# A change to a kernel

A Trainium2 kernel in raw Bass. Each change is traced through the code before it is run; then its result is given, and at the end why.

## The inputs

From the reference program:

~~~python
D_MODEL = 2048
BATCH = 1
SEQ = 256
DEPTH = 2
GRID_W = 64
CTX_LEN = 256
ROPE_THETA = 10000.0
Q_BLOCK = 128
LN_EPS = 1e-6
RMS_EPS = 1e-6
A_HEADS = 8
A_Q_LORA = 768
A_KV_LORA = 512
A_NOPE = 128
A_ROPE = 64
A_V = 128
A_SCALE = (A_NOPE + A_ROPE) ** -0.5
B_HEADS = 8
B_KV_HEADS = 2
B_GROUP = B_HEADS // B_KV_HEADS
B_HEAD_DIM = 128
B_SCALE = B_HEAD_DIM ** -0.5
A_WIDTH = A_HEADS * A_V
B_WIDTH = B_HEADS * B_HEAD_DIM
ATTN_WIDTH = A_WIDTH + B_WIDTH
ATTN_IN = A_Q_LORA + A_KV_LORA + A_ROPE + B_WIDTH + 2 * B_KV_HEADS * B_HEAD_DIM + ATTN_WIDTH
C_EXPAND = 2
C_WIDTH = C_EXPAND * D_MODEL
C_GROUPS = 16
C_GROUP_DIM = C_WIDTH // C_GROUPS
N_EVEN = (DEPTH + 1) // 2
N_ODD = DEPTH // 2
DEEPNORM_ALPHA = (2.0 * DEPTH) ** 0.25
DEEPNORM_BETA = (8.0 * DEPTH) ** -0.25
DEPTH_2 = 1
CHUNK = 64
D_MIX = D_MODEL
D_CONV = D_MIX // 2
D_SSM = D_MIX - D_CONV
CONV_WIDTH = 31
SSM_GROUP = 16
SSM_GROUPS = D_SSM // SSM_GROUP
SSM_STATE = 64
N_MEM = 256
MEM_HEADS = 4
EPS = 1e-6
def setup_inputs(seed=0):
    out = dict(first_inputs(seed))
    for name, value in second_inputs(seed + 1).items():
        if name != "x":
            out[name + "_2"] = value
    return out
def setup_inputs(seed=0):
    import zlib
    import numpy as np
    out = dict(_drawn_inputs(seed))
    spreads = {}
    factors = {'ctx': 7.685,
     'c_ctx': 4.068,
     'ada_b': 8.0,
     'ln_b': 3.04,
     'wq_b': 7.668,
     'q_lora_norm': 8.0,
     'kv_lora_norm': 8.0,
     'wkv_b': 3.464,
     'q_norm_b': 8.0,
     'k_norm_b': 8.0,
     'conv_ln_b_2': 4.048,
     'ssm_lam_re_2': 64.0,
     'norm_mem_g_2': 8.0,
     'mem_norm_g_2': 6.256,
     'norm_ffn_g_2': 8.0,
     'peer_w_q_2': 2.935,
     'peer_keys_2': 2.911,
     'peer_u_2': 3.246,
     'peer_v_2': 2.948}
    for name, (base, spread) in spreads.items():
        noise = np.random.default_rng([zlib.crc32(name.encode()), seed]).standard_normal(out[name].shape)
        drawn = base * np.exp(spread * noise) if base else spread * noise
        out[name] = __import__('jax').numpy.asarray(drawn.astype(out[name].dtype))
    for name, factor in factors.items():
        out[name] = (out[name] * factor).astype(out[name].dtype)
    return out
~~~

## The kernel

This version passes the check below. Parts that the changes do not touch are left out, as marked.

~~~python
from contextlib import ExitStack
import numpy as np
import concourse.bass as bass
from concourse import mybir
F32 = mybir.dt.float32
U32 = mybir.dt.uint32
ACT = mybir.ActivationFunctionType
ALU = mybir.AluOpType
AX_X = mybir.AxisListType.X
P = 128
D = 2048
KD = D // P
SEQ = 256
NT = SEQ // P
EPS = 1e-6
ALPHA = (2.0 * 2) ** 0.25
Q_LORA, KV_LORA, ROPE_A, HEADS, HD = 768, 512, 64, 8, 128
# ... lines 18 to 20 left out
C_WIDTH, C_GROUPS, C_DIM = 4096, 16, 256
D_CONV, TAPS = 1024, 31
# ... lines 23 to 28 stand in the diff
SLOT = 4096
RING = 4
ARENA = 30 * 1024
LOWEST = -3.0e38
# ... lines 33 to 41 left out
class Engine:
    def __init__(self, eng, sem):
        self.eng, self.sem, self.count, self.seen = eng, sem, 0, {}
    def wait(self, *marks):
        for m in marks:
            if m is None:
                continue
            if isinstance(m, list):
                self.wait(*m)
                continue
            sem, value = m
            if self.seen.get(sem.name, 0) < value:
                self.eng.wait_ge(sem, value)
                self.seen[sem.name] = value
    def done(self, ins):
        self.count += 1
        ins.then_inc(self.sem, 1)
        return (self.sem, self.count)
    def last(self):
        return (self.sem, self.count) if self.count else None
class DmaSem:
    def __init__(self, sem):
        self.sem, self.count = sem, 0
    def done(self, ins):
        self.count += 16
        ins.then_inc(self.sem, 16)
        return (self.sem, self.count)
class Banks:
    def __init__(self, banks):
        self.banks, self.free, self.at = banks, [None] * len(banks), 0
    def take(self):
        i = self.at
        self.at = (i + 1) % len(self.banks)
        return i
class Core:
    def __init__(self, nc, ctx):
        self.nc, self.ctx = nc, ctx
        self.PE = Engine(nc.tensor, self.sem("pe_done"))
        self.V = Engine(nc.vector, self.sem("dve_done"))
        self.A = Engine(nc.scalar, self.sem("act_done"))
        self.G = Engine(nc.gpsimd, self.sem("pool_done"))
        self.S = Engine(nc.sync, self.sem("sp_done"))
        self.ring = self.sb("ring", [P, RING, SLOT])
        self.ring_sems = [DmaSem(self.sem(f"ring_slot{i}")) for i in range(RING)]
        self.ring_free = [None] * RING
        self.ring_at = 0
        self.ring_held = [False] * RING
        self.arena = self.sb("arena", [P, ARENA])
# ... lines 90 to 95 stand in the diff
        return self.ctx.enter_context(self.nc.sbuf_tensor(name, shape, dt))
    def ps(self, name):
        return self.ctx.enter_context(self.nc.psum_tensor(name, [P, 512], F32))
    def at(self, first, *shape):
        n = 1
        for s in shape:
            n *= s
        assert first + n <= ARENA, (first, shape)
        ap = self.arena[:, first:first + n]
        if len(shape) == 2:
            return ap.rearrange("p (a b) -> p a b", a=shape[0])
# ... lines 107 to 115 stand in the diff
        n = 1
        for s in shape:
            n *= s
        ap = self.ring[:, i, 0:n]
        if len(shape) == 2:
            ap = ap.rearrange("p (a b) -> p a b", a=shape[0])
        self.S.wait(after)
        return ap, self.ring_sems[i].done(self.nc.sync.dma_start(ap, src)), i
    def take_slot(self):
# ... lines 125 to 129 left out
        self.S.wait(self.ring_free[i])
        return i
    def release(self, slot, *marks):
        self.ring_free[slot] = list(marks)
        self.ring_held[slot] = False
    def evac(self, dst, src, ready, scale=None, bias=None, same=False):
        if not same:
            self.flip ^= 1
        if self.flip:
            self.V.wait(ready)
            if scale is None:
                return self.V.done(self.nc.vector.tensor_copy(dst, src))
            if bias is None:
                return self.V.done(self.nc.vector.tensor_scalar(dst, src, scale, None, ALU.mult))
            return self.V.done(self.nc.vector.tensor_scalar(dst, src, scale, bias, ALU.mult, ALU.add))
        self.A.wait(ready)
        if scale is None:
            return self.A.done(self.nc.scalar.copy(dst, src))
        if bias is None:
            return self.A.done(self.nc.scalar.activation(dst, src, ACT.Identity, scale=scale))
        return self.A.done(self.nc.scalar.activation(dst, src, ACT.Identity, bias=bias, scale=scale))
    def linear_rows(self, W, n0, n1, lhs, tiles, lhs_ready, evac, kc=8):
        nc, PE = self.nc, self.PE
        K = W.shape[0] // P
        PE.wait(lhs_ready)
        for n in range(n0, n1, 512):
            w = min(512, n1 - n)
            ids = [self.lin.take() for _ in tiles]
            for i in ids:
                PE.wait(self.lin.free[i])
            for c in range(0, K, kc):
                wt, arrived, slot = self.load(
                    W[c * P:(c + kc) * P, n:n + w].rearrange("(k p) n -> p k n", p=P), kc, w)
                PE.wait(arrived)
                for i, t in zip(ids, tiles):
                    for k in range(kc):
                        mm = nc.tensor.matmul(self.lin.banks[i][:, 0:w], lhs(c + k, t), wt[:, k, :],
                                              start=(c + k == 0), stop=(c + k == K - 1))
                    mark = PE.done(mm)
# ... lines 169 to 174 stand in the diff
        per = min(4, 512 // R)
        PE.wait(rhs_ready)
        for n in range(n0, n1, 512):
            w = min(512, n1 - n)
            nj = w // P
            ids = [self.lin.take() for _ in range(0, nj, per)]
            for i in ids:
                PE.wait(self.lin.free[i])
            for c in range(0, K, kc):
                wt, arrived, slot = self.load(
                    W[c * P:(c + kc) * P, n:n + w].rearrange("(k p) n -> p k n", p=P), kc, w)
                PE.wait(arrived)
                for j in range(nj):
                    i = ids[j // per]
                    out = self.lin.banks[i][:, (j % per) * R:(j % per + 1) * R]
                    for k in range(kc):
                        mm = nc.tensor.matmul(out, wt[:, k, j * P:(j + 1) * P], rhs(c + k),
                                              start=(c + k == 0 and j % per == 0), stop=(c + k == K - 1),
                                              skip_group_check=True)
                    if j % per == per - 1 or j == nj - 1:
                        mark = PE.done(mm)
                        if c + kc == K:
                            j0 = j - j % per
# ... lines 198 to 203 stand in the diff
        kk = max(1, 4 // nt)
        for k0 in range(0, nk, kk):
            i = self.aux.take()
            PE.wait(self.aux.free[i])
            ks = range(k0, min(nk, k0 + kk))
            for k in ks:
                for t in range(nt):
                    a = src(k, t)
                    f = a.shape[1]
                    mm = nc.tensor.transpose(
# ... lines 214 to 223 left out
    def rstd(self, dst, src, ready, mul, tmp):
        nc, V, A = self.nc, self.V, self.A
        v, s = tmp
        V.wait(ready)
# ... lines 228 to 231 left out
        V.wait(V.done(nc.vector.reciprocal(dst, s)))
        V.wait(V.done(nc.vector.tensor_tensor(s, dst, dst, ALU.mult)))
        V.wait(V.done(nc.vector.tensor_tensor(s, s, v, ALU.mult)))
        V.wait(V.done(nc.vector.tensor_scalar(s, s, -0.5, 1.5, ALU.mult, ALU.add)))
# ... lines 236 to 238 left out
    def layer_norm_rows(self, src, dst, ready):
        nc, V = self.nc, self.V
        V.wait(ready)
# ... lines 242 to 253 left out
    def rms_rows(self, src, dst, ready, junk):
        nc, V, A = self.nc, self.V, self.A
        A.wait(ready, V.last())
# ... lines 257 to 265 left out
    def spread_column(self, col, dst, ready):
        nc, PE, V = self.nc, self.PE, self.V
        for b in range(4):
            i = self.aux.take()
            V.wait(ready, PE.last())
# ... lines 271 to 274 left out
            mm = nc.tensor.matmul(self.aux.banks[i][:, :], self.ones[:, :],
# ... lines 276 to 281 left out
    def col(self, name, j=None):
        a, w = COLS[name]
        return self.colpack[:, a:a + w] if j is None else self.colpack[:, a + j:a + j + 1]
def constants(c, I):
    nc = c.nc
    c.ident = c.sb("ident", [P, P])
    c.ones = c.sb("ones", [P, P])
    c.diag = c.sb("diag", [P, 4, P])
    c.colpack = c.sb("colpack_sb", [P, NCOLS])
    c.rope = c.sb("rope_sb", [P, NT, 192])
    c.bn = c.sb("bn", [P, NT, 4, 6])
# ... lines 293 to 298 stand in the diff
                     (c.rope, I["rope"])):
        m = s.done(nc.sync.dma_start(dst[:], src))
    for e in (c.PE, c.V, c.A, c.G):
        e.wait(m)
def softmax_rows(c, psum, ready, scale, prob, n, tmp):
    nc, V, A = c.nc, c.V, c.A
    V.wait(ready)
    V.wait(V.done(nc.vector.tensor_reduce(tmp[:, 0:1], psum, AX_X, ALU.max)))
    m = V.done(nc.vector.tensor_scalar(tmp[:, 1:2], tmp[:, 0:1], -scale, None, ALU.mult))
    A.wait(m)
    m = A.done(nc.scalar.activation(prob, psum, ACT.Exp, bias=tmp[:, 1:2], scale=scale, accum_out=tmp[:, 2:3]))
# ... lines 310 to 368 stand in the diff
        m = V.done(ins)
        V.wait(m)
        return m
    vt = nc.vector.tensor_tensor
    vs = nc.vector.tensor_scalar
    A.wait(A.done(nc.scalar.activation(dt, c.col("log_dt"), ACT.Exp)))
# ... lines 375 to 408 left out
    v(vt(t1, li, li, ALU.mult))
    v(vt(t0, t0, t1, ALU.add))
# ... lines 411 to 454 stand in the diff
    x1, x2 = xe[:, :, :, 0], xe[:, :, :, 1]
    C = cos.unsqueeze(1).broadcast_to([P, heads, half])
    S = sin.unsqueeze(1).broadcast_to([P, heads, half])
# ... lines 458 to 462 left out
    V.wait(V.done(nc.vector.tensor_tensor(t[3], x2, C, ALU.mult)))
# ... lines 464 to 467 left out
def post_norm(c, H, gate_row, g_slot, m_g, base_ready):
    nc, V = c.nc, c.V
    m = c.layer_norm_rows(lambda t: H[:, t, :], lambda t: H[:, t, :], base_ready)
    gb, arrived, slot = g_slot
    V.wait(arrived, m)
# ... lines 473 to 486 left out
def stage_attention(c, I):
    nc, PE, V, A = c.nc, c.PE, c.V, c.A
    K1 = 1024
# ... lines 490 to 502 left out
    kbT = c.at(base + 8704, KV_HEADS, 2 * SEQ)
    kpeT = c.at(base + 9728, 2 * SEQ)
# ... lines 505 to 517 stand in the diff
        c.release(slot, PE.last())
    W = I["w_in_attn"][0]
# ... lines 520 to 536 left out
    junk = qa[:, 0, 0:1024]
    A.wait(m_z)
    V.wait(m_z, m_qn)
    for t in range(NT):
        A.wait(A.done(nc.scalar.activation(junk[:, 0:Q_LORA], cq[:, t, :], ACT.Square, accum_out=c.st[:, 24 + t:25 + t])))
    for t in range(4):
        A.wait(A.done(nc.scalar.activation(junk[:, 0:KV_LORA], ckv[:, t, :], ACT.Square, accum_out=c.st[:, 28 + t:29 + t])))
# ... lines 544 to 551 left out
    sq = qa[:, 1, 0:1024].rearrange("p (h d) -> p h d", h=8)
    V.wait(m_low)
    for t in range(NT):
        x = qb[:, t, :].rearrange("p (h d) -> p h d", h=8)
        V.wait(V.done(nc.vector.tensor_tensor(sq, x, x, ALU.mult)))
        V.wait(V.done(nc.vector.tensor_reduce(ss[:, 0, t * 8:t * 8 + 8], sq, AX_X, ALU.add)))
    for t in range(4):
        x = kb[:, t, :].rearrange("p (h d) -> p h d", h=2)
        V.wait(V.done(nc.vector.tensor_tensor(sq[:, 0:2, :], x, x, ALU.mult)))
# ... lines 561 to 563 left out
    tmp = qa.rearrange("p a b -> p (a b)")
    for t in range(4):
        parts = [(kb, KV_HEADS, 1, 16 + t * 2)] + ([(qb, HEADS, 0, t * 8)] if t < NT else [])
        for x, heads, g, at in parts:
            r = ss[:, 1, at:at + heads]
            xv = x[:, t, :].rearrange("p (h d) -> p h d", h=heads)
            V.wait(V.done(nc.vector.tensor_tensor(xv, xv, r.unsqueeze(2).broadcast_to([P, heads, HD]), ALU.mult)))
            V.wait(V.done(nc.vector.tensor_tensor(xv, xv, qn[:, g, :].unsqueeze(1).broadcast_to([P, heads, HD]), ALU.mult)))
# ... lines 572 to 595 left out
    Wkv = I["wkv_b"][0]
    for half in range(2):
        wt, arrived, slot = c.load(Wkv[:, half * 1024:(half + 1) * 1024].rearrange("(k p) n -> p k n", p=P), 4, 1024)
# ... lines 599 to 617 left out
    tmp = c.diag[:, :, :].rearrange("p a b -> p (a b)")
# ... lines 619 to 647 left out
        marks = []
# ... lines 649 to 654 left out
    def mix(h, m_p):
# ... lines 656 to 670 left out
        for k in range(4):
            v = va[:, k, h * HD:(h + 1) * HD] if h < HEADS else vb[:, k, (h - HEADS) // 4 * HD:((h - HEADS) // 4 + 1) * HD]
            mm = nc.tensor.matmul(c.aux.banks[i][:, 0:SEQ], v, probT[:, h % 2, k, :], start=(k == 0), stop=(k == 3))
# ... lines 674 to 676 left out
        c.aux.free[i] = [V.done(nc.vector.tensor_tensor(gT[:, h, :], gT[:, h, :], c.aux.banks[i][:, 0:SEQ], ALU.mult))]
# ... lines 678 to 683 left out
    c.barrier()
    return gT
# ... lines 686 to 695 stand in the diff
                                              in1=u, op0=ALU.mult, op1=ALU.add))
        return [m]
    c.linear_rows(W, 0, D, lhs, range(NT), lhs_ready, evac, kc=kc)
    V.wait(V.last())
    return V.last()
def stage_attention_out(c, I, gT):
# ... lines 702 to 709 stand in the diff
                       H, x, [arrived, m_gate])
    c.release(slot, m)
    post_norm(c, H, gate_row, load_gb(c, I, 0), None, m)
    return H
def stage_fourier(c, I, H):
    nc, PE, V, A = c.nc, c.PE, c.V, c.A
    K1 = 1024
# ... lines 717 to 719 left out
    yT = c.at(20 * K1, C_WIDTH // P, SEQ)
# ... lines 721 to 728 stand in the diff
    W = I["w_in_fourier"][0]
    c.linear_rows(W, 0, C_WIDTH, lambda k, t: hT[:, k, t * P:(t + 1) * P], range(NT), m_h,
                  lambda t, n, w, ps, r: [c.evac(u[:, t, n:n + w], ps, r)])
    m_u = [V.last(), A.last()]
    def evac_gate(j, cnt, ps, ready):
        A.wait(ready)
# ... lines 735 to 737 left out
    c.barrier()
    AB = c.at(4 * K1, 2, 2, 512)
    ab_read = [None, None]
    PE.wait(m_dft, m_u)
    for g in range(C_GROUPS):
        par = g % 2
        marks = []
        for ch in range(2):
# ... lines 746 to 756 left out
        PE.wait(marks)
# ... lines 758 to 771 left out
        c.aux.free[i] = [V.done(nc.vector.tensor_tensor(y, y, c.aux.banks[i][:, :].rearrange("p (a b) -> p a b", b=SEQ), ALU.mult))]
    m_y = V.last()
    c.barrier()
# ... lines 775 to 778 left out
    c.barrier()
def column_sums(c, x, nk, square, ready, tmp):
    nc, PE, G = c.nc, c.PE, c.G
    i = c.aux.take()
    if square:
        G.wait(ready)
        ready = G.done(nc.gpsimd.tensor_tensor(tmp, x, x, ALU.mult))
        x = tmp
    PE.wait(ready, c.aux.free[i])
    for k in range(nk):
        mm = nc.tensor.matmul(c.aux.banks[i][:, 0:SEQ], c.ones[:, :], x[:, k, :], start=(k == 0), stop=(k == nk - 1))
    return i, PE.done(mm)
def stage_mixer(c, I, dr, H):
    nc, PE, V, A, G = c.nc, c.PE, c.V, c.A, c.G
    K1 = 1024
# ... lines 794 to 799 left out
    hn = c.at(13 * K1, NT, D)
# ... lines 801 to 807 left out
    W = I["w_in_2"][0]
# ... lines 809 to 816 left out
    c.linear_cols(W, 0, D_CONV, rhs, SEQ, m_h, to(aT))
# ... lines 818 to 824 stand in the diff
    tabs, arrived, slot_t = c.load(I["s5_b"].rearrange("(k p) n -> p k n", p=P), 8, 256)
    m_tab = arrived
# ... lines 827 to 833 stand in the diff
    x = c.at(o, 2, S_TILES, 32)
    V.done(nc.vector.tensor_tensor(CK[:, 0], C[:, 0], kr, ALU.mult))
    V.done(nc.vector.tensor_tensor(x[:, 0], C[:, 1], ki, ALU.mult))
    V.done(nc.vector.tensor_tensor(CK[:, 1], C[:, 0], ki, ALU.mult))
    V.wait(V.done(nc.vector.tensor_tensor(x[:, 1], C[:, 1], kr, ALU.mult)))
    V.done(nc.vector.tensor_tensor(CK[:, 0], CK[:, 0], x[:, 0], ALU.subtract))
# ... lines 840 to 846 stand in the diff
        i = c.aux.take()
        PE.wait(c.aux.free[i])
        for tap in range(TAPS):
            q = tap % 4
            A.wait(dg_read[q])
            m = A.done(nc.scalar.activation(dg[:, q, :], c.ident[:, :], ACT.Copy,
                                            scale=c.col("conv_w", k * TAPS + tap)))
            PE.wait(m)
            mm = nc.tensor.matmul(c.aux.banks[i][:, 0:SEQ], dg[:, q, :], cpad[:, k, tap:tap + SEQ],
# ... lines 856 to 858 left out
        c.aux.free[i] = [A.done(nc.scalar.activation(convT[:, k, :], c.aux.banks[i][:, 0:SEQ], ACT.Identity,
                                                     bias=c.col("conv_b", k)))]
    states_read = None
    pool_done = None
    for bt in range(S_TILES // S_BATCH):
        E, m_e, slot_e = c.load(dr["phase"][bt], 2 * S_BATCH, SEQ, after=c.phases_stored)
        V.wait(m_e, states_read, pool_done)
        G.wait(m_e, states_read)
        for jj in range(S_BATCH):
# ... lines 868 to 886 left out
            V.wait(V.done(nc.vector.tensor_tensor(b[:, jj, :], tc[:, 1, :], ts[:, 0, :], ALU.subtract)))
# ... lines 888 to 892 left out
        G.wait(m)
        G.done(nc.gpsimd.tensor_tensor(t3, t1, sinv, ALU.mult))
        G.wait(G.done(nc.gpsimd.tensor_tensor(t4, t2, cosv, ALU.mult)))
# ... lines 896 to 903 left out
        for cc in range(S_BATCH // 4):
            i = c.aux.take()
            PE.wait(c.aux.free[i], m_re, m_im)
            for q in range(4):
# ... lines 908 to 911 left out
                mm = nc.tensor.matmul(out, CK[:, 1, j, :], t3[:, jj, :], start=False, stop=True)
# ... lines 913 to 915 left out
            m = V.done(nc.vector.scalar_tensor_tensor(out=ysT[:, k, :], in0=uT[:, k, :], scalar=c.col("ssm_d", k),
                                                      in1=c.aux.banks[i][:, 0:SEQ], op0=ALU.mult, op1=ALU.add))
            c.aux.free[i] = [m]
# ... lines 919 to 925 stand in the diff
    cen = c.at(o + 6 * K1, NC, SEQ)
# ... lines 927 to 939 left out
    c.aux.free[i] = [V.last()]
# ... lines 941 to 943 left out
    c.aux.free[i] = [V.last()]
    V.wait(V.done(nc.vector.tensor_tensor(cen, cen, spread(stat[:, 1, :]), ALU.mult)))
    A.wait(V.last())
    for k in range(NC):
        m = A.done(nc.scalar.activation(convT[:, k, :], cen[:, k, :], ACT.Silu, bias=c.col("conv_ln_b", k),
                                        scale=c.col("conv_ln_g", k)))
    V.wait(m_sg)
    m_ys = V.done(nc.vector.tensor_tensor(ysT, zT, sg, ALU.mult))
    for x, m_x, name, tt in ((convT, m, "grp_conv", tmp), (ysT, m_ys, "grp_ssm", tmp2)):
        i, m1 = column_sums(c, x, NC, True, m_x, tt)
        c.rstd(stat[:, 1, :], c.aux.banks[i][:, 0:SEQ], m1, 1.0 / D_CONV, (stat[:, 2, :], stat[:, 3, :]))
        c.aux.free[i] = [V.last()]
# ... lines 956 to 961 left out
def add_product(c, W, lhs, ready, H):
    nc, V = c.nc, c.V
    def evac(t, n, w, ps, r):
        V.wait(r)
# ... lines 966 to 972 stand in the diff
    hn = c.at(4 * K1, NT, D)
    hT = c.at(8 * K1, KD, SEQ)
# ... lines 975 to 987 left out
    KT, m_k, slot_k = c.load(dr["memk"].rearrange("p a b -> p (a b)"), KD * SEQ, after=c.mem_kv_stored)
    KT = KT.rearrange("p (a b) -> p a b", b=SEQ)
    VV, m_v, slot_v = c.load(dr["memv"].rearrange("p a b -> p (a b)"), NT * D)
    VV = VV.rearrange("p (a b) -> p a b", b=D)
    PE.wait(m_q, m_k)
    KH = MEM_HD // P
    banks = []
# ... lines 995 to 1003 left out
    for h, (i, m) in enumerate(banks):
        marks = []
# ... lines 1006 to 1009 left out
        c.lin.free[i] = marks
# ... lines 1011 to 1018 left out
        c.aux.free[i] = [e]
        PE.wait(e, m_v)
        for j in range(KH):
# ... lines 1022 to 1025 left out
            for k in range(NT):
                mm = nc.tensor.matmul(c.aux.banks[i][:, (j % 2) * SEQ:(j % 2 + 1) * SEQ], VV[:, k, d:d + P],
# ... lines 1028 to 1031 left out
                                        c.aux.banks[i][:, :].rearrange("p (a b) -> p a b", a=2), m)]
    c.release(slot_v, PE.last())
# ... lines 1034 to 1053 stand in the diff
    K1 = 1024
    hn = c.at(4 * K1, NT, D)
    hT = c.at(8 * K1, KD, SEQ)
    qT = c.at(12 * K1, E_HEADS, SEQ)
    keys = c.at(14 * K1, E_HEADS, E_KEYS)
    m = c.rms_rows(lambda t: H[:, t, :], lambda t: hn[:, t, :], V.last(), c.at(12 * K1, D))
    A.wait(A.last())
    g_row, arrived, slot = c.load(I["norm_ffn_g_2"][0].partition_broadcast(P), D)
    V.wait(arrived)
    for t in range(NT):
        m = V.done(nc.vector.tensor_tensor(hn[:, t, :], hn[:, t, :], g_row, ALU.mult))
    V.wait(m)
    c.release(slot, m)
# ... lines 1067 to 1074 stand in the diff
    sc = c.at(15 * K1, E_HEADS * 2, E_KEYS)
    cand = c.at(17 * K1, E_HEADS, TOPK, TOPK)
# ... lines 1077 to 1087 left out
    e1 = small[:, 9, 0:E_SLOTS].rearrange("p (h k) -> p h k", h=8)
    e2 = small[:, 10, 0:E_SLOTS].rearrange("p (h k) -> p h k", h=8)
# ... lines 1090 to 1100 stand in the diff
            for sd, i in enumerate(ids):
                PE.wait(c.lin.free[i])
                r = slice(sd * E_HALF, (sd + 1) * E_HALF)
                for h in range(4):
                    mm = nc.tensor.matmul(c.lin.banks[i][:, h * E_KEYS:(h + 1) * E_KEYS],
                                          qT[r, h0 + h, t * P:(t + 1) * P], keys[r, h0 + h, :],
                                          start=True, stop=True, skip_group_check=True)
                m = PE.done(mm)
                V.wait(m)
# ... lines 1110 to 1125 stand in the diff
        V.done(nc.vector.tensor_copy(small[:, 7, 0:E_SLOTS], pi))
        V.wait(V.done(nc.vector.tensor_copy(small[:, 8, 0:E_SLOTS], pj)))
        iot = c.iota[:, :].unsqueeze(1).broadcast_to([P, TOPK, TOPK])
        for f, sd, e in ((pif, 0, e1), (pjf, 1, e2)):
            for h in range(E_HEADS):
                V.done(nc.vector.tensor_tensor(eq[:, h], f[:, h, :].unsqueeze(2).broadcast_to([P, TOPK, TOPK]), iot, ALU.is_equal))
            V.wait(V.last())
# ... lines 1133 to 1142 stand in the diff
        m = A.done(nc.scalar.activation(g[:, t, :], g[:, t, :], ACT.Exp))
        V.wait(m)
# ... lines 1145 to 1151 stand in the diff
    read = [None] * NG
    for i in range(RING):
        read[2 * i] = read[2 * i + 1] = c.ring_free[i]
# ... lines 1155 to 1163 stand in the diff
        for table in (U, VT):
            for k in range(E_SLOTS):
                q = n % NG
                n += 1
                G.wait(read[q])
                m = gsem[q].done(nc.gpsimd.indirect_dma_start(
                    bufs[q], None, table, bass.IndirectOffsetOnAxis(ap=idx[:, t, k:k + 1], axis=0)))
# ... lines 1171 to 1185 stand in the diff
                V.wait(V.done(nc.vector.tensor_tensor(act[:, t, :], act[:, t, :], g[:, t, :], ALU.mult)))
    m = c.rms_rows(lambda t: H[:, t, :], lambda t: H[:, t, :], V.last(), junk)
    V.wait(m_f)
    for t in range(NT):
        m = V.done(nc.vector.tensor_tensor(H[:, t, :], H[:, t, :], f_row, ALU.mult))
        c.S.wait(m)
        m = store.done(nc.sync.dma_start(out[0, t * P:(t + 1) * P, :], H[:, t, :]))
    c.S.wait(m)
def program(nc, I, out):
    with ExitStack() as ctx:
        dr = {
            "memk": nc.dram_tensor("mem_keys", (P, KD, SEQ), F32, kind="Internal").ap(),
# ... lines 1198 to 1213 stand in the diff
        stage_memory(c, I, dr, H)
        stage_experts(c, I, H, out)
def _columns(v):
    return np.ascontiguousarray(np.asarray(v).reshape(-1, P).T)
def kernel(**inputs):
# ... lines 1219 to 1270 left out
    in_map, I = {}, {}
    for name, a in arrays.items():
        a = _np.ascontiguousarray(a)
        in_map[f"in_{name}"] = a
        I[name] = nc.dram_tensor(f"in_{name}", a.shape, _mybir.dt.from_np(a.dtype), kind="ExternalInput").ap()
# ... lines 1276 to 1279 left out
~~~

## The check

Each version is built for the chip and then run in the instruction-level simulator with its race detector on. The run must end, and the outputs must be finite and agree with the reference within bounds. A version can fail by a data race, a semaphore race, a deadlock, NaN or inf, wrong values, a read of memory that it has not written, or a refusal by the build. The simulator fills memory that was never written with NaN and refuses most reads of bytes that still belong to an earlier tile. The race detector takes semaphore waits and drains, with what follows from them, as order. Queue order serves between TensorE's matmuls and transposes, except in the row-tile case below; on another engine it does not order a compute instruction's write after an earlier compute instruction's read, whatever the distance. It also counts as data races, when nothing orders them, two engines on one PSUM bank and 32-partition quadrant, reads included; two matmuls from different row tiles of one tiling mode into one bank and quadrant; and two Pool instructions in which different Q7 cores both read or both write the same 16 partitions, the cores being counted from each operand's start partition. A wait on an engine's compute instruction covers its earlier compute instructions. Most reads of SBUF or PSUM bytes last written under another tensor's name are refused, padding included.

## Change 1, to the kernel above

~~~diff
--- before.py
+++ after.py
@@ -23,6 +23,7 @@
 S_GROUPS, S_DIM, S_STATE = 64, 16, 64
 S_TILES = S_GROUPS * S_STATE // P
 S_BATCH = 8
+PH_TILES = 2
 MEM_HEADS, MEM_HD = 4, 512
 E_HEADS, E_KEYS, E_HALF, TOPK = 8, 128, 64, 16
 E_SLOTS = E_HEADS * TOPK
@@ -90,6 +91,16 @@
         self.lin = Banks([self.ps(f"lin{i}") for i in range(4)])
         self.aux = Banks([self.ps(f"aux{i}") for i in range(4)])
         self.flip = 0
+        self.background = []
+        self.steps = 1
+    def step(self, n=None):
+        n = self.steps if n is None else n
+        left = n or -1
+        while self.background and left:
+            if next(self.background[0], None) is None:
+                self.background.pop(0)
+            else:
+                left -= 1
     def sem(self, name):
         return self.ctx.enter_context(self.nc.semaphore(name))
     def sb(self, name, shape, dt=F32):
@@ -107,9 +118,10 @@
         if len(shape) == 3:
             return ap.rearrange("p (a b c) -> p a b c", a=shape[0], b=shape[1])
         return ap
-    def barrier(self):
-        marks = [e.last() for e in (self.PE, self.V, self.A, self.G)]
-        for e in (self.PE, self.V, self.A, self.G):
+    def barrier(self, pool=False):
+        engines = (self.PE, self.V, self.A) + ((self.G,) if pool else ())
+        marks = [e.last() for e in engines]
+        for e in engines:
             e.wait(marks)
     def load(self, src, *shape, after=None):
         i = self.take_slot()
@@ -169,6 +181,7 @@
                     if c + kc == K:
                         self.lin.free[i] = evac(t, n, w, self.lin.banks[i][:, 0:w], mark)
                 self.release(slot, mark)
+                self.step()
     def linear_cols(self, W, n0, n1, rhs, R, rhs_ready, evac, kc=8):
         nc, PE = self.nc, self.PE
         K = W.shape[0] // P
@@ -198,6 +211,7 @@
                             cnt = j - j0 + 1
                             self.lin.free[i] = evac((n - n0) // P + j0, cnt, self.lin.banks[i][:, 0:cnt * R], mark)
                 self.release(slot, mark)
+                self.step()
     def turn(self, src, dst, nk, nt, ready, gain=None, shift=None):
         nc, PE = self.nc, self.PE
         PE.wait(ready)
@@ -293,6 +307,8 @@
     c.mv = c.sb("mv", [P, NT, 2])
     c.st = c.sb("st", [P, 64])
     c.iota = c.sb("iota_sb", [P, 16])
+    c.macc = c.sb("mod_sums", [P, 2, 512])
+    c.cv = c.sb("silu_c", [P, 2, KD])
     c.mod = c.sb("mod", [P, 2, 48, 2])
     s = DmaSem(c.sem("constants"))
     for dst, src in ((c.ident, I["ident"]), (c.colpack, I["colpack"]), (c.iota, I["iota"]), (c.ones, I["ones"]),
@@ -310,59 +326,79 @@
     V.wait(m)
     V.wait(V.done(nc.vector.reciprocal(tmp[:, 3:4], tmp[:, 2:3])))
     return V.done(nc.vector.tensor_scalar(prob, prob, tmp[:, 3:4], None, ALU.mult)), m
+def modulation(c, I, layer, blocks, who):
+    nc, PE, V = c.nc, c.PE, c.V
+    W = I["ada_w"][layer]
+    reduced = None
+    for n in blocks:
+        for ch in range(2):
+            wt, arrived, slot = c.load(
+                W[ch * 8 * P:(ch + 1) * 8 * P, n:n + 512].rearrange("(k p) n -> p k n", p=P), 8, 512)
+            V.wait(arrived)
+            for k in range(8):
+                kk = ch * 8 + k
+                for w in range(who):
+                    acc, cv = c.macc[:, w, :], c.cv[:, w, kk:kk + 1]
+                    if kk == 0:
+                        V.wait(reduced)
+                        V.done(nc.vector.tensor_scalar(acc, wt[:, 0, :], cv, None, ALU.mult))
+                    else:
+                        V.wait((V.sem, V.count - who + 1))
+                        V.done(nc.vector.scalar_tensor_tensor(out=acc, in0=wt[:, k, :], scalar=cv, in1=acc,
+                                                              op0=ALU.mult, op1=ALU.add))
+            c.release(slot, V.last())
+            done = V.last()
+            yield True
+        i = c.aux.take()
+        PE.wait(done, c.aux.free[i])
+        for j in range(4):
+            for w in range(who):
+                mm = nc.tensor.matmul(c.aux.banks[i][:, j * who + w:j * who + w + 1],
+                                      c.macc[:, w, j * P:(j + 1) * P], c.ones[:, 0:1], start=True, stop=True)
+        reduced = PE.done(mm)
+        V.wait(reduced)
+        j = n // P
+        c.m_mod = V.done(nc.vector.tensor_tensor(
+            c.mod[:, layer, j:j + 4, 0:who], c.aux.banks[i][:, 0:4 * who].rearrange("p (a b) -> p a b", b=who),
+            c.col("ada_b%d" % layer)[:, j:j + 4].unsqueeze(2).broadcast_to([P, 4, who]), ALU.add))
+        if D <= n < 2 * D:
+            V.wait(c.m_mod)
+            c.m_mod = V.done(nc.vector.tensor_scalar(c.mod[:, layer, j:j + 4, 0:who], c.mod[:, layer, j:j + 4, 0:who],
+                                                     1.0, None, ALU.add))
+        c.aux.free[i] = [c.m_mod]
+        yield True
 def stage_start(c, I, dr):
     nc, PE, V, A = c.nc, c.PE, c.V, c.A
     memT = c.at(0, KD, SEQ)
     KT = c.at(4096, KD, SEQ)
     VV = c.at(8192, NT, D)
     junk = c.at(12288, D)
-    cv = c.at(16384, 2, KD)
     mem, arrived, slot = c.load(I["mem_2"][0].rearrange("(t p) d -> p t d", p=P), NT, D)
-    A.wait(arrived)
-    m_cv = A.done(nc.scalar.activation(cv, c.col("cvec").rearrange("p (a b) -> p a b", a=2), ACT.Silu))
+    V.wait(A.done(nc.scalar.activation(c.cv[:, :, :], c.col("cvec").rearrange("p (a b) -> p a b", a=2), ACT.Silu)))
     V.wait(arrived)
     m = c.rms_rows(lambda t: mem[:, t, :], lambda t: mem[:, t, :], arrived, junk)
     mT = c.turn(lambda k, t: mem[:, t, k * P:(k + 1) * P], lambda k: memT[:, k, :], KD, NT, m,
                 gain=lambda k: c.col("memn_g", k))
     c.release(slot, PE.last())
-    def evac_mod(layer):
-        def go(j, cnt, ps, ready):
-            V.wait(ready)
-            b = c.col("ada_b%d" % layer)[:, j:j + cnt].unsqueeze(2).broadcast_to([P, cnt, 2])
-            return [V.done(nc.vector.tensor_tensor(c.mod[:, layer, j:j + cnt, :],
-                                                   ps.rearrange("p (a b) -> p a b", b=2), b, ALU.add))]
-        return go
-    def ada(layer, n):
-        W = I["ada_w"][layer]
-        c.linear_cols(W, n, n + 512, lambda k: cv[:, :, k], 2, m_cv,
-                      lambda j, cnt, ps, r: evac_mod(layer)(n // P + j, cnt, ps, r))
-    blocks = [(l, n) for l in range(2) for n in range(0, 3 * D, 512)]
+    c.background = [modulation(c, I, 0, range(0, 2 * D, 512), 2), modulation(c, I, 0, range(2 * D, 3 * D, 512), 1),
+                    modulation(c, I, 1, range(0, 3 * D, 512), 1)]
+    c.steps = 2
     Wkv = I["w_kv_mem_2"][0]
-    for i in range(8):
-        for l, n in blocks[3 * i:3 * i + 3]:
-            ada(l, n)
-        n = i * 512
-        if i < 4:
-            c.linear_cols(Wkv, n, n + 512, lambda k: memT[:, k, :], SEQ, mT,
-                          lambda j, cnt, ps, r: [c.evac(KT[:, n // P + j:n // P + j + cnt, :],
-                                                        ps.rearrange("p (a b) -> p a b", b=SEQ), r)])
-        else:
-            c.linear_rows(Wkv, n, n + 512, lambda k, t: memT[:, k, t * P:(t + 1) * P], range(NT), mT,
-                          lambda t, nn, w, ps, r: [c.evac(VV[:, t, nn - D:nn - D + w], ps, r)])
-    V.wait(V.last())
-    for l in range(2):
-        m = V.done(nc.vector.tensor_scalar(c.mod[:, l, 16:32, :], c.mod[:, l, 16:32, :], 1.0, None, ALU.add))
-    V.wait(m)
-    c.m_mod = m
+    c.linear_cols(Wkv, 0, D, lambda k: memT[:, k, :], SEQ, mT,
+                  lambda j, cnt, ps, r: [c.evac(KT[:, j:j + cnt, :], ps.rearrange("p (a b) -> p a b", b=SEQ), r)])
+    c.linear_rows(Wkv, D, 2 * D, lambda k, t: memT[:, k, t * P:(t + 1) * P], range(NT), mT,
+                  lambda t, n, w, ps, r: [c.evac(VV[:, t, n - D:n - D + w], ps, r)])
     c.S.wait(V.last(), A.last())
     s = DmaSem(c.sem("mem_kv_stored"))
     s.done(nc.sync.dma_start(dr["memk"], KT))
     c.mem_kv_stored = s.done(nc.sync.dma_start(dr["memv"], VV))
+    c.steps = 1
+    c.m_shift = c.m_mod
 def stage_phases(c, I, dr):
     nc, V, A, G = c.nc, c.V, c.A, c.G
     c.rho = c.sb("rho", [P, S_TILES])
     c.kap = c.sb("kap", [P, 2, S_TILES])
-    T = c.at(16448, 10, S_TILES)
+    T = c.sb("phase_tmp", [P, 8, S_TILES])
     dt, x, th, cs, sn, t0, t1, t2 = (T[:, i, :] for i in range(8))
     lr, li = c.col("lam_re"), c.col("lam_im")
     def v(ins):
@@ -411,44 +447,47 @@
     v(nc.vector.reciprocal(t1, t0))
     v(vt(kr, kr, t1, ALU.mult))
     v(vt(ki, ki, t1, ALU.mult))
-    s = DmaSem(c.sem("phases_stored"))
-    E = c.at(17408, 2, S_BATCH, SEQ)
-    tmp = c.at(17408 + 4096, 2, S_BATCH, SEQ // 2)
+    c.phases_stored = DmaSem(c.sem("phases_stored"))
+    E = c.sb("phase", [P, 2, PH_TILES, SEQ])
+    tmp = c.sb("phase_products", [P, 2, PH_TILES, SEQ // 2])
+    c.G.wait(V.last(), A.last())
+    pt = nc.gpsimd.tensor_tensor
     stored = None
-    for b in range(S_TILES // S_BATCH):
-        lo, hi = b * S_BATCH, (b + 1) * S_BATCH
-        V.wait(stored)
-        v(nc.vector.memset(E[:, 0, :, 0:1], 1.0))
-        v(nc.vector.memset(E[:, 1, :, 0:1], 0.0))
-        v(nc.vector.tensor_copy(E[:, 0, :, 1], cs[:, lo:hi]))
-        v(nc.vector.tensor_copy(E[:, 1, :, 1], sn[:, lo:hi]))
+    def g(ins):
+        m = G.done(ins)
+        G.wait(m)
+        return m
+    for b in range(S_TILES // PH_TILES):
+        lo, hi = b * PH_TILES, (b + 1) * PH_TILES
+        G.wait(stored)
+        G.done(nc.gpsimd.memset(E[:, 0, :, 0:1], 1.0))
+        G.done(nc.gpsimd.memset(E[:, 1, :, 0:1], 0.0))
+        G.done(nc.gpsimd.tensor_copy(E[:, 0, :, 1], cs[:, lo:hi]))
+        g(nc.gpsimd.tensor_copy(E[:, 1, :, 1], sn[:, lo:hi]))
         n = 2
-        cn, sq, tt, uu = T[:, 6, 0:S_BATCH], T[:, 7, 0:S_BATCH], T[:, 8, 0:S_BATCH], T[:, 9, 0:S_BATCH]
+        cn, sq, tt, uu = t0[:, 0:PH_TILES], t0[:, 8:8 + PH_TILES], t1[:, 0:PH_TILES], t1[:, 8:8 + PH_TILES]
         while n < SEQ:
             a, d = E[:, 0, :, n - 1], E[:, 1, :, n - 1]
-            v(vt(tt, a, cs[:, lo:hi], ALU.mult))
-            v(vt(uu, d, sn[:, lo:hi], ALU.mult))
-            v(vt(cn, tt, uu, ALU.subtract))
-            v(vt(tt, a, sn[:, lo:hi], ALU.mult))
-            v(vt(uu, d, cs[:, lo:hi], ALU.mult))
-            v(vt(sq, tt, uu, ALU.add))
-            C = cn.unsqueeze(2).broadcast_to([P, S_BATCH, n])
-            S = sq.unsqueeze(2).broadcast_to([P, S_BATCH, n])
+            G.done(pt(tt, a, cs[:, lo:hi], ALU.mult))
+            g(pt(uu, d, sn[:, lo:hi], ALU.mult))
+            g(pt(cn, tt, uu, ALU.subtract))
+            G.done(pt(tt, a, sn[:, lo:hi], ALU.mult))
+            g(pt(uu, d, cs[:, lo:hi], ALU.mult))
+            g(pt(sq, tt, uu, ALU.add))
+            C = cn.unsqueeze(2).broadcast_to([P, PH_TILES, n])
+            S = sq.unsqueeze(2).broadcast_to([P, PH_TILES, n])
             e0, e1 = E[:, 0, :, 0:n], E[:, 1, :, 0:n]
             x0, x1 = tmp[:, 0, :, 0:n], tmp[:, 1, :, 0:n]
-            V.done(vt(x0, e0, C, ALU.mult))
-            v(vt(x1, e1, S, ALU.mult))
-            v(vt(E[:, 0, :, n:2 * n], x0, x1, ALU.subtract))
-            V.done(vt(x0, e0, S, ALU.mult))
-            v(vt(x1, e1, C, ALU.mult))
-            m = v(vt(E[:, 1, :, n:2 * n], x0, x1, ALU.add))
+            G.done(pt(x0, e0, C, ALU.mult))
+            g(pt(x1, e1, S, ALU.mult))
+            g(pt(E[:, 0, :, n:2 * n], x0, x1, ALU.subtract))
+            G.done(pt(x0, e0, S, ALU.mult))
+            g(pt(x1, e1, C, ALU.mult))
+            g(pt(E[:, 1, :, n:2 * n], x0, x1, ALU.add))
             n *= 2
-        G = c.G
-        G.wait(m)
-        stored = s.done(nc.gpsimd.dma_start(dr["phase"][b].rearrange("p (e x) -> p e x", e=2),
-                                            E.rearrange("p e a b -> p e (a b)")))
+        dst = dr["phase"][lo // S_BATCH].rearrange("p (e a x) -> p e a x", e=2, a=S_BATCH)
+        stored = c.phases_stored.done(nc.gpsimd.dma_start(dst[:, :, lo % S_BATCH:lo % S_BATCH + PH_TILES, :], E[:]))
     c.phases_stored = stored
-    V.wait(stored)
 def rope_rows(c, x, cos, sin, heads, half, tmp):
     nc, V = c.nc, c.V
     xe = x.rearrange("p h (f two) -> p h f two", two=2)
@@ -505,13 +544,13 @@
     qn = c.sb("qk_norm", [P, 2, HD])
     ss = c.sb("head_ss", [P, 3, 24])
     s = DmaSem(c.sem("qk_norm_loaded"))
-    s.done(nc.gpsimd.dma_start(qn[:, 0, :], I["q_norm_b"][0].partition_broadcast(P)))
-    m_qn = s.done(nc.gpsimd.dma_start(qn[:, 1, :], I["k_norm_b"][0].partition_broadcast(P)))
+    s.done(nc.scalar.dma_start(qn[:, 0, :], I["q_norm_b"][0].partition_broadcast(P)))
+    m_qn = s.done(nc.scalar.dma_start(qn[:, 1, :], I["k_norm_b"][0].partition_broadcast(P)))
     ready = []
     for w, (name, who) in enumerate((("x", 0), ("ctx", 1))):
         rows, arrived, slot = c.load(I[name][0].rearrange("(t p) d -> p t d", p=P), NT, D)
         m = c.layer_norm_rows(lambda t: rows[:, t, :], lambda t: rows[:, t, :], arrived)
-        A.wait(c.m_mod)
+        A.wait(c.m_shift)
         ready += c.turn(lambda k, t: rows[:, t, k * P:(k + 1) * P], lambda k: hT[:, k, w * SEQ:(w + 1) * SEQ],
                         KD, NT, m, gain=lambda k: c.mod[:, 0, 16 + k, who:who + 1],
                         shift=lambda k: c.mod[:, 0, k, who:who + 1])
@@ -686,10 +725,12 @@
 def gated_residual(c, W, lhs, lhs_ready, gate_row, H, x, x_ready, kc=8):
     nc, V = c.nc, c.V
     V.wait(x_ready)
+    products = c.at(6 * 1024, 2, 512)
+    turn = [0]
     def evac(t, n, w, ps, r):
         V.wait(r)
-        u = c.evac_tmp[:, c.tmp_at, :]
-        c.tmp_at ^= 1
+        u = products[:, turn[0], :]
+        turn[0] ^= 1
         m = V.done(nc.vector.tensor_tensor(u, ps, gate_row[:, n:n + w], ALU.mult))
         V.wait(m)
         m2 = V.done(nc.vector.scalar_tensor_tensor(out=H[:, t, n:n + w], in0=x[:, t, n:n + w], scalar=ALPHA,
@@ -702,8 +743,6 @@
     nc = c.nc
     H = c.at(0, NT, D)
     gate_row = c.at(4096, D)
-    c.evac_tmp = c.sb("evac_tmp", [P, 2, 512])
-    c.tmp_at = 0
     m_gate = c.spread_column(c.mod[:, 0, 32:48, 0], gate_row, c.m_mod)
     x, arrived, slot = c.load(I["x"][0].rearrange("(t p) d -> p t d", p=P), NT, D)
     m = gated_residual(c, I["w_out_attn"][0], lambda k, t: gT[:, k, t * P:(t + 1) * P], c.V.last(), gate_row,
@@ -721,8 +760,8 @@
     dft = c.at(28 * K1, NT, 512)
     ndft = c.at(29 * K1, NT, 256)
     s = DmaSem(c.sem("dft_loaded"))
-    s.done(nc.gpsimd.dma_start(dft, I["dft"].rearrange("(t p) n -> p t n", p=P)))
-    m_dft = s.done(nc.gpsimd.dma_start(ndft, I["ndft"].rearrange("(t p) n -> p t n", p=P)))
+    s.done(nc.scalar.dma_start(dft, I["dft"].rearrange("(t p) n -> p t n", p=P)))
+    m_dft = s.done(nc.scalar.dma_start(ndft, I["ndft"].rearrange("(t p) n -> p t n", p=P)))
     m = c.layer_norm_rows(lambda t: H[:, t, :], lambda t: xn[:, t, :], V.last())
     m_h = c.turn(lambda k, t: xn[:, t, k * P:(k + 1) * P], lambda k: hT[:, k, :], KD, NT, m,
                  gain=lambda k: c.mod[:, 1, 16 + k, 0:1], shift=lambda k: c.mod[:, 1, k, 0:1])
@@ -818,7 +857,7 @@
     c.linear_cols(W, D_CONV, 2 * D_CONV, rhs, SEQ, m_h, to_sigmoid)
     V.wait(V.last(), A.last())
     m_c = V.done(nc.vector.tensor_tensor(cpad[:, :, PAD:], aT, gT, ALU.mult))
-    c.barrier()
+    c.barrier(pool=True)
     o = 13 * K1
     a, b, t1, t2, t3, t4 = (c.at(o + 2 * K1 * i, S_BATCH, SEQ) for i in range(6))
     pre = c.at(o + 12 * K1, 4, 512)
@@ -827,7 +866,7 @@
     C = c.at(o + 4 * K1, 2, S_TILES, 32)
     CK = c.at(27 * K1, 2, S_TILES, 32)
     s = DmaSem(c.sem("s5_c_loaded"))
-    m_c_in = s.done(nc.gpsimd.dma_start(C.rearrange("p a b h -> p (a b h)"), I["s5_c"]))
+    m_c_in = s.done(nc.scalar.dma_start(C.rearrange("p a b h -> p (a b h)"), I["s5_c"]))
     V.wait(m_c_in)
     kr = c.kap[:, 0, :].unsqueeze(2).broadcast_to([P, S_TILES, 32])
     ki = c.kap[:, 1, :].unsqueeze(2).broadcast_to([P, S_TILES, 32])
@@ -840,7 +879,7 @@
     V.wait(V.done(nc.vector.tensor_tensor(CK[:, 1], CK[:, 1], x[:, 1], ALU.add)))
     m_ck = V.done(nc.vector.tensor_scalar(CK[:, 1], CK[:, 1], -1.0, None, ALU.mult))
     V.wait(m_ck)
-    dg = c.sb("conv_diag", [P, 4, P])
+    dg = c.diag
     dg_read = [None] * 4
     PE.wait(m_c, m_zero)
     def conv_tile(k):
@@ -919,7 +958,7 @@
         states_read = PE.last()
         conv_tile(2 * bt + 1)
     c.release(slot_t, PE.last())
-    c.barrier()
+    c.barrier(pool=True)
     zT = c.at(o, NC, SEQ)
     sg = c.at(o + 2 * K1, NC, SEQ)
     tmp = c.at(o + 4 * K1, NC, SEQ)
@@ -966,7 +1005,7 @@
         return [V.done(nc.vector.tensor_tensor(H[:, t, n:n + w], H[:, t, n:n + w], ps, ALU.add))]
     c.linear_rows(W, 0, D, lhs, range(NT), ready, evac)
     V.wait(V.last())
-    c.barrier()
+    c.barrier(pool=True)
 def stage_memory(c, I, dr, H):
     nc, PE, V, A = c.nc, c.PE, c.V, c.A
     K1 = 1024
@@ -1034,20 +1073,19 @@
     add_product(c, I["w_o_mem_2"][0], lambda k, t: oT[:, k, t * P:(t + 1) * P], [V.last(), A.last()], H)
 def top16(c, lists, vals, idx, n):
     nc, V = c.nc, c.V
-    for q in range(n):
-        V.done(nc.vector.max(vals(q)[:, 0:8], lists(q)))
-    V.wait(V.last())
-    for q in range(n):
-        V.done(nc.vector.max_index(idx(q)[:, 0:8], vals(q)[:, 0:8], lists(q)))
-    V.wait(V.last())
-    for q in range(n):
-        V.done(nc.vector.match_replace(lists(q), vals(q)[:, 0:8], lists(q), LOWEST))
-    V.wait(V.last())
-    for q in range(n):
-        V.done(nc.vector.max(vals(q)[:, 8:16], lists(q)))
-    V.wait(V.last())
-    for q in range(n):
-        V.done(nc.vector.max_index(idx(q)[:, 8:16], vals(q)[:, 8:16], lists(q)))
+    passes = (
+        lambda q: nc.vector.max(vals(q)[:, 0:8], lists(q)),
+        lambda q: nc.vector.max_index(idx(q)[:, 0:8], vals(q)[:, 0:8], lists(q)),
+        lambda q: nc.vector.match_replace(lists(q), vals(q)[:, 0:8], lists(q), LOWEST),
+        lambda q: nc.vector.max(vals(q)[:, 8:16], lists(q)),
+        lambda q: nc.vector.max_index(idx(q)[:, 8:16], vals(q)[:, 8:16], lists(q)),
+    )
+    for one in passes:
+        V.wait(V.last())
+        for q in range(n):
+            V.done(one(q))
+            if q % 4 == 3:
+                yield True
     V.wait(V.last())
 def stage_experts(c, I, H, out):
     nc, PE, V, A, G = c.nc, c.PE, c.V, c.A, c.G
@@ -1067,8 +1105,8 @@
     m_h = c.turn(lambda k, t: hn[:, t, k * P:(k + 1) * P], lambda k: hT[:, k, :], KD, NT, m)
     V.wait(A.last())
     s = DmaSem(c.sem("keys_loaded"))
-    G.wait(V.last())
-    m_keys = s.done(nc.gpsimd.dma_start(keys, I["keysT"]))
+    A.wait(V.last())
+    m_keys = s.done(nc.scalar.dma_start(keys, I["keysT"]))
     c.linear_cols(I["peer_w_q_2"][0], 0, E_HEADS * 2 * E_HALF, lambda k: hT[:, k, :], SEQ, m_h,
                   lambda j, cnt, ps, r: [c.evac(qT[:, j:j + cnt, :], ps.rearrange("p (a b) -> p a b", b=SEQ), r)])
     PE.wait(m_keys, V.last(), A.last())
@@ -1090,11 +1128,11 @@
     idxf = small[:, 11, 0:E_SLOTS]
     hsum = small[:, 12, 0:E_HEADS]
     pair = small[:, 12, 128:144]
-    g = c.sb("gates", [P, NT, E_SLOTS])
-    act = c.sb("acts", [P, NT, E_SLOTS])
-    idx = c.sb("experts", [P, NT, E_SLOTS], U32)
-    m_idx = []
-    for t in range(NT):
+    g = c.at(25 * K1, NT, E_SLOTS)
+    act = c.at(25 * K1 + 256, NT, E_SLOTS)
+    idx = c.at(25 * K1 + 512, NT, E_SLOTS).bitcast(U32)
+    m_idx = [None] * NT
+    def choose(t):
         scv = sc.rearrange("p (h s) n -> p h s n", s=2)
         for h0 in range(0, E_HEADS, 4):
             ids = [c.lin.take(), c.lin.take()]
@@ -1110,16 +1148,17 @@
                 c.lin.free[i] = [V.done(nc.vector.tensor_copy(
                     scv[:, h0:h0 + 4, sd, :], c.lin.banks[i][:, :].rearrange("p (a b) -> p a b", a=4)))]
         V.wait(V.last())
+        yield True
         i1q = i1.rearrange("p (q k) -> p q k", k=TOPK)
         v1q = small[:, 0, :].rearrange("p (q k) -> p q k", k=TOPK)
-        top16(c, lambda q: sc[:, q, :], lambda q: v1q[:, q, :], lambda q: i1q[:, q, :], 2 * E_HEADS)
+        yield from top16(c, lambda q: sc[:, q, :], lambda q: v1q[:, q, :], lambda q: i1q[:, q, :], 2 * E_HEADS)
         V.done(nc.vector.tensor_copy(small[:, 2, :], i1))
         V.wait(V.done(nc.vector.tensor_tensor(
             cand, v1[:, :, 0, :].unsqueeze(3).broadcast_to([P, E_HEADS, TOPK, TOPK]),
             v1[:, :, 1, :].unsqueeze(2).broadcast_to([P, E_HEADS, TOPK, TOPK]), ALU.add)))
         tv = top.rearrange("p (h k) -> p h k", h=8)
         pv = pos.rearrange("p (h k) -> p h k", h=8)
-        top16(c, lambda q: cand[:, q, :, :].rearrange("p a b -> p (a b)"), lambda q: tv[:, q, :],
+        yield from top16(c, lambda q: cand[:, q, :, :].rearrange("p a b -> p (a b)"), lambda q: tv[:, q, :],
               lambda q: pv[:, q, :], E_HEADS)
         V.done(nc.vector.tensor_scalar(pi, pos, 4, None, ALU.logical_shift_right))
         V.wait(V.done(nc.vector.tensor_scalar(pj, pos, 15, None, ALU.bitwise_and)))
@@ -1133,10 +1172,12 @@
             V.wait(V.done(nc.vector.tensor_tensor(
                 eq, eq, i1f[:, :, sd, :].unsqueeze(2).broadcast_to([P, E_HEADS, TOPK, TOPK]), ALU.mult)))
             V.wait(V.done(nc.vector.tensor_reduce(e, eq, AX_X, ALU.add)))
+            yield True
         V.wait(V.done(nc.vector.scalar_tensor_tensor(out=idxf, in0=small[:, 9, 0:E_SLOTS], scalar=float(E_KEYS),
                                                      in1=small[:, 10, 0:E_SLOTS], op0=ALU.mult, op1=ALU.add)))
         m = V.done(nc.vector.tensor_copy(idx[:, t, :], idxf))
-        m_idx.append(m)
+        m_idx[t] = m
+        yield True
         gt = g[:, t, :].rearrange("p (h k) -> p h k", h=8)
         m = V.done(nc.vector.tensor_tensor(gt, tv, tv[:, :, 0:1].broadcast_to([P, E_HEADS, TOPK]), ALU.subtract))
         A.wait(m)
@@ -1145,7 +1186,10 @@
         V.wait(V.done(nc.vector.tensor_reduce(hsum, gt, AX_X, ALU.add)))
         V.wait(V.done(nc.vector.reciprocal(hsum, hsum)))
         V.wait(V.done(nc.vector.tensor_tensor(gt, gt, hsum.unsqueeze(2).broadcast_to([P, E_HEADS, TOPK]), ALU.mult)))
-    c.barrier()
+    for _ in choose(0):
+        pass
+    later = choose(1)
+    c.barrier(pool=True)
     NG = 2 * RING
     bufs = [c.ring[:, i // 2, (i % 2) * D:(i % 2 + 1) * D] for i in range(NG)]
     gsem = [DmaSem(c.sem(f"gather{i}")) for i in range(NG)]
@@ -1155,9 +1199,10 @@
     junk = c.at(8 * K1, D)
     n = 0
     store = DmaSem(c.sem("out_stored"))
-    f_row = c.at(12 * K1, D)
+    f_row = c.at(10 * K1, D)
     s = DmaSem(c.sem("final_g_loaded"))
-    m_f = s.done(nc.sync.dma_start(f_row, I["final_norm_g_2"].partition_broadcast(P))) if c.S.wait(V.last(), A.last(), PE.last()) is None else None
+    c.S.wait(V.last(), A.last(), PE.last())
+    m_f = s.done(nc.sync.dma_start(f_row, I["final_norm_g_2"].partition_broadcast(P)))
     U, VT = I["peer_u_2"][0], I["peer_v_2"][0]
     for t in range(NT):
         G.wait(m_idx[t])
@@ -1171,15 +1216,18 @@
                 V.wait(m)
                 if table is U:
                     m = V.done(nc.vector.tensor_tensor_reduce(
-                        out=junk, in0=bufs[q], in1=hn[:, t, :], scale=1.0, scalar=0.0, op0=ALU.mult, op1=ALU.add,
+                        out=bufs[q], in0=bufs[q], in1=hn[:, t, :], scale=1.0, scalar=0.0, op0=ALU.mult, op1=ALU.add,
                         accum_out=act[:, t, k:k + 1]))
                 else:
+                    V.wait(V.last())
                     m = V.done(nc.vector.scalar_tensor_tensor(
                         out=H[:, t, :], in0=bufs[q], scalar=act[:, t, k:k + 1], in1=H[:, t, :],
                         op0=ALU.mult, op1=ALU.add))
                 read[q] = m
-                V.wait(m)
+                next(later, None)
             if table is U:
+                for _ in later:
+                    pass
                 A.wait(V.last())
                 m = A.done(nc.scalar.activation(act[:, t, :], act[:, t, :], ACT.Gelu_apprx_tanh))
                 V.wait(m)
@@ -1198,16 +1246,15 @@
             "memv": nc.dram_tensor("mem_values", (P, NT, D), F32, kind="Internal").ap(),
             "phase": nc.dram_tensor("phases", (S_TILES // S_BATCH, P, 2 * S_BATCH * SEQ), F32, kind="Internal").ap(),
         }
-        dr["phase"] = dr["phase"]
         c = Core(nc, ctx)
         constants(c, I)
+        stage_phases(c, I, dr)
         stage_start(c, I, dr)
         c.V.wait(c.mem_kv_stored)
         c.A.wait(c.mem_kv_stored)
-        stage_phases(c, I, dr)
-        c.barrier()
         gT = stage_attention(c, I)
         H = stage_attention_out(c, I, gT)
+        c.step(0)
         c.barrier()
         stage_fourier(c, I, H)
         stage_mixer(c, I, dr, H)
~~~

### Trace

1. Hunks in order.
- `PH_TILES = 2`; `Core.background`, `steps`, `step()`; `barrier` drops Pool unless `pool=True`.
- `linear_rows` and `linear_cols` call `step()` after each release.
- New SBUF: `macc` [P,2,512], `cv` [P,2,16].
- `modulation` is a generator over ring slots, `macc`, aux banks and `mod`; `stage_start` queues three; `m_shift` is new.
- `stage_phases` moves to Pool, with own tensors `phase_tmp`, `phase`, `phase_products`, and runs before `stage_start`.
- The `qk_norm`, `dft`, `s5_c` and `keys` DMAs move to the Activation queue.
- `gated_residual` uses arena words 6144..7167; `dg` becomes `c.diag`.
- Experts: `top16` and `choose` are generators; `g`, `act`, `idx` sit at 25K words; `f_row` is at 10K; the product goes in place into `bufs[q]`; waits move.
- `program`: the barrier before attention is gone, and `c.step(0)` is added.

2. `step`. With `n=1`, `left` is 1 and one yield makes it 0. With `n=0`, `left = -1` stays nonzero until the list is empty. A finished generator is popped without spending a step. Closed.

3. Is `macc` accumulated in order? With `who=2`, after kk=0 the two writes have counts c-1 and c. For kk=1, w=0 the wait is `V.count - who + 1` = c-1, the write of w=0. For w=1 the count is c+1 and the wait is c, the write of w=1. With `who=1` it waits on the last instruction. After a yield, foreign V instructions only raise the awaited value, and a later mark covers earlier ones. At kk=15 the release mark is `V.last()`, and PE waits for `done`.

4. Does a later generator, starting with `reduced = None`, overwrite `macc` under PE? Every block ends with `V.wait(reduced)` before its bias add, so V has already waited for the earlier generator's last PE read. Closed by that wait.

5. The reduction. `lhsT` is `macc[:, w, j*P:(j+1)*P]` and `rhs` is `ones[:, 0:1]`, giving a [128,1] column at `j*who+w`. For `who=2` that is columns 0..7, read back as (4,2). Each matmul both starts and stops. The Trainium skill (PSUM) says a start clears bits, not data, over the bank, so columns already finished survive. The bank is protected by `c.aux.free[i]` before and `c.m_mod` after. Groups left open in lin across a step are in other banks. The +1 applies for n=2048..3584, so j=16..28, which is the old 16:32.

6. Is layer 0's shift and scale ready at `m_shift`? Its generator has 8 blocks of 3 yields, 24. `linear_cols` over 0..2048 has 4*2 = 8 calls and `linear_rows` also 8; at `steps=2` that is 32 yields. The first generator finishes, and 8 yields go to the gate generator. The gate needs 12, so 4 remain. Attention's wide input projection calls `step` at least twice per 512 columns, which completes them before `spread_column` waits on `c.m_mod`. `step(0)` and the next barrier finish layer 1 before Fourier reads it. Only column 0 is read of the parts computed with `who=1`.

7. Does attention overwrite `memT` or `KT` without the barrier? The evacuations of the last V/A pair waited for the last PE marks. S executed `c.S.wait(V.last(), A.last())` before the two stores, and V and A wait for `mem_kv_stored`, value 32. Thus both writers follow PE's reads, each other's accesses and the store reads. PE's first attention work waits for their outputs. Closed.

8. Pool phases. `tt` and `uu` are issued, `g(...)` waits, `cn` reads them and waits, then `tt` is rewritten. `cn`/`sq` are `t0` columns 0..1 and 8..9; `tt`/`uu` likewise in `t1`; `cs` and `sn` are separate rows. For n=2 the source is column 1 and columns 2..3 are written; for n=16, columns 16..31; for n=128, columns 128..255, with products 128 wide, exactly `SEQ // 2`. The next pass waits for `stored` before its memsets. The last pass has lo=30: block 3, tiles 6..7. Sixteen DMAs give mark 256. Pool operands all start at partition 0, so cores own the same partitions. The skill warns that program order does not fence Pool cores; every dependent pair here also has a wait.

9. Does Pool without barriers touch arena bytes early? Its phase work uses only named tensors. The mixer's loop follows `barrier(pool=True)`, as do its tail and later stages. The lines that create `m_zero` are left out, so the engine of that memset cannot be checked. The load of phases has `after=c.phases_stored`.

10. DMAs on Activation. `qn` is a fresh tensor. `dft` and `C` follow barriers including A; `keys` has `A.wait(V.last())` after `add_product`'s barrier. Consumers wait for `m_qn`, `m_dft`, `m_c_in`, `m_keys`. These are plain fp32 copies, legal there.

11. `products` occupies 6144..7167, behind `gate_row` (4096..6143) in attention. Turns alternate, and a later evac's `V.wait(m)` covers the read from two evacs before. Both callers come after a barrier. The placement of `gT` is left out. `c.diag` was last used by `spread_column` and is behind the mixer's barrier before A rewrites it.

12. Space, in bytes: arena 122880, ring 65536, sum 188416. Constants `ident` 512, `ones` 512, `diag` 2048, `rope` 1536, `bn` 192, `mv` 16, `st` 256, `iota` 64, `macc` 4096, `cv` 128, `mod` 768 add 10128. Phase tensors 128+256+1024+4096+2048 = 7552; `qn` and `ss` 1312. The sum is 207408 against about 212,800 (about 208 KiB), leaving about 5,400 for `colpack` and hidden small tensors. `NCOLS` is left out; some 560 columns would take 2240. It appears to fit, but narrowly.

13. Experts, the interleaving. `choose(1)` yields 1, then 20 for 16 lists, 10 for 8 lists, 2 and 1: 34, fewer than the 128 U gathers. The `next(later, None)` calls of these gathers finish its tail before t=1, so `G.wait(m_idx[1])` has a real mark. Every pass begins with `V.wait(V.last())`, so `match_replace` follows both reads of the lists. `choose(1)` still needs `qT` (12K..14K) and `keys` (14K..15K); `f_row` at 10K..12K misses both and replaces only `hT`, after `c.S.wait(... PE.last())`.

14. Were the removed V waits needed? U products write distinct `bufs[q]` and distinct `act` columns, so dropping the old wait leaves no overlap. Trip n=0 uses buffer 0 and n=8 uses it again: G waits for `read[0]`, which covers the in-place write, and V waits for the new gather. VT updates of `H` have `V.wait(V.last())` in front. After k=127 A waits for `V.last()` before Gelu. `idx` row 0 is read by DMAs while row 1 is written: disjoint bytes.

15. Score matmuls: the row tiles of `sd` 0 and 1 use the two banks of `ids`; on reuse `PE.wait(c.lin.free[i])` orders them through V. All waits name instructions already emitted, so no cycle forms.

16. No fault follows from the printed lines. The riskiest new access is attention's overwrite of stage-start arena bytes without a barrier, closed by `c.V.wait(c.mem_kv_stored)` and its A twin. Residual risk lies in the unseen `m_zero` engine, unseen arena placements and the narrow space margin. The forecast is a pass.

Verdict before the run: it passes the check (chance of passing: 75 in 100).

### Result

The version passed the check.

## Why change 1 passed

A near version failed with a data race:

~~~text
RaceCondition: Single-core race (core 0)
WRITE(arena) without proper synchronization with prior op WRITE(arena) which is DVE instruction #1667, but this WRITE is only synchronized with DVE instructions through #1662.
Prior Instruction I-12384 : DVE TENSOR_TENSOR_REDUCE wait:S[gather2]>=16 out=[dt.float32@arena_set+8192:[[30720, 128], [1, 2048]], dt.float32@arena_set+25858:[[30720, 128], [1, 1]]] in=[dt.float32@ring_set+4096:[[16384, 128], [1, 2048]], dt.float32@arena_set+4096:[[30720, 128], [1, 2048]], 0, 1] isa_opcode=174 verify=True op_name=TENSOR_TENSOR_REDUCE rd1_en=True subdim=0 shape=CustomDveShape.TTSS imm2=0.0 row=1 perf_max=0 stateful=False 
[cut]
~~~

From that version to this one:

~~~diff
--- before.py
+++ after.py
@@ -1217,5 +1217,5 @@
                 if table is U:
                     m = V.done(nc.vector.tensor_tensor_reduce(
-                        out=junk, in0=bufs[q], in1=hn[:, t, :], scale=1.0, scalar=0.0, op0=ALU.mult, op1=ALU.add,
+                        out=bufs[q], in0=bufs[q], in1=hn[:, t, :], scale=1.0, scalar=0.0, op0=ALU.mult, op1=ALU.add,
                         accum_out=act[:, t, k:k + 1]))
                 else:
~~~

The easiest place to break was the run of expert products on the Vector engine. The earlier kernel ended each trip with `V.wait(m)`, so all products could share `out=junk`. Change 1 puts `next(later, None)` there, and a U trip no longer waits for the previous product. The line that keeps this right is `out=bufs[q]`. Neighbouring trips write different ring buffers and different `act` columns. A buffer is reused eight gathers later, after `G.wait(read[q])` and then `V.wait(m)` on the new gather.

The near version kept `out=junk`. Its message shows #1667, waiting on gather2, writing arena word 8192 (`junk`) and word 25858, which is `act` column 2: trip k=2. A later arena write is ordered only through #1662. The emission fits: after k=1, `top16` runs `V.wait(V.last())` (#1662) and issues four `max`; then comes k=2 (#1667). Four more `max` follow without a wait, then k=3 writes `junk` again. The message does not name that second writer, so k=3 is likely.

The rule comes from the message and the check: two writes to the same bytes on this engine need a wait or an explicit drain between them, as queue order does not serve. The Trainium skill likewise denies that the DRAIN makes a same-engine read-after-write safe, but says nothing of this write-after-write. Behaviour on a chip was not run.

The trace in hindsight. The forecast was right. Step 14 decided it: "U products write distinct `bufs[q]` and distinct `act` columns", with the reuse closed by `read[0]` and the new gather's wait. The near run confirms that this was the point at risk, although step 16 named the overwrite of stage-start bytes as the riskiest access. The 34 yields of step 13, the 24 and 12 of step 6 and the 207408 bytes of step 12 recount correctly. Step 12 guessed the width of `colpack`, step 9 left the engine behind `m_zero` open, and step 11 left the placement of `gT` open. The pass settles that the space fits and that the checker sees no race in the last two.

To carry over. When a change removes a per-trip wait on the Vector engine, look for scratch outputs that every trip overwrites, even those never read. Each needs a wait or an explicit drain before the same bytes are written again, or else a separate destination per trip in flight, with a wait or an explicit drain before reuse.
